# A change to a kernel

A Trainium2 kernel in Tile. Each change is traced through the code before it is run; then its result is given, and at the end why.

## The inputs

From the reference program:

~~~python
D_MODEL = 1024
BATCH = 1
SEQ = 512
DEPTH = 2
N_META = 16
CHUNK = 128
PAD_FRONT = (-N_META) % CHUNK
RET_HEADS = 4
RET_QK_DIM = D_MODEL // 8
RET_V_DIM = 2 * RET_QK_DIM
RET_QK_W = RET_HEADS * RET_QK_DIM
RET_V_W = RET_HEADS * RET_V_DIM
CONV_CH = D_MODEL
CONV_WIDTH = 31
MIX_IN_EVEN = 2 * RET_QK_W + 2 * RET_V_W + 2 * CONV_CH
MIX_OUT_EVEN = RET_V_W + CONV_CH
RET_DECAY_OFFSET = 5.0
ROPE_BASE = 10000.0
SB_HEADS = 16
SB_HEAD_DIM = D_MODEL // SB_HEADS
D_FF = 4 * D_MODEL
EPS = 1e-6
N_EVEN = (DEPTH + 1) // 2
N_ODD = DEPTH // 2
kernel_name = "hybrid_retention_conformer_stickbreaking_trunk"
_first_inputs = setup_inputs
_drawn_inputs = setup_inputs
def setup_inputs(seed: int = 0) -> dict:
    key = jax.random.key(seed)
    ks = jax.random.split(key, 17)
    nrm = lambda kk, shape, s: jax.random.normal(kk, shape, jnp.float32) * s
    return {
        "x": nrm(ks[0], (BATCH, SEQ, D_MODEL), 1.0),
        "meta": nrm(ks[1], (N_META, D_MODEL), 1.0),
        "norm_mix_g": 1.0 + nrm(ks[2], (DEPTH, D_MODEL), 0.02),
        "norm_mlp_g": 1.0 + nrm(ks[3], (DEPTH, D_MODEL), 0.02),
        "even_w_in": nrm(ks[4], (N_EVEN, D_MODEL, MIX_IN_EVEN), D_MODEL ** -0.5),
        "even_ret_gn_g": 1.0 + nrm(ks[5], (N_EVEN, RET_HEADS, RET_V_DIM), 0.02),
        "even_conv_w": nrm(ks[6], (N_EVEN, CONV_WIDTH, CONV_CH), CONV_WIDTH ** -0.5),
        "even_conv_b": nrm(ks[7], (N_EVEN, CONV_CH), 0.01),
        "even_conv_ln_g": 1.0 + nrm(ks[8], (N_EVEN, CONV_CH), 0.02),
        "even_conv_ln_b": nrm(ks[9], (N_EVEN, CONV_CH), 0.01),
        "even_w_out": nrm(ks[10], (N_EVEN, MIX_OUT_EVEN, D_MODEL), MIX_OUT_EVEN ** -0.5),
        "odd_w_qkv": nrm(ks[11], (N_ODD, D_MODEL, 3 * D_MODEL), D_MODEL ** -0.5),
        "odd_q_norm_g": 1.0 + nrm(ks[12], (N_ODD, SB_HEAD_DIM), 0.02),
        "odd_k_norm_g": 1.0 + nrm(ks[13], (N_ODD, SB_HEAD_DIM), 0.02),
        "odd_w_o": nrm(ks[14], (N_ODD, D_MODEL, D_MODEL), D_MODEL ** -0.5),
        "mlp_w1": nrm(ks[15], (DEPTH, D_MODEL, D_FF), D_MODEL ** -0.5),
        "mlp_w2": nrm(ks[16], (DEPTH, D_FF, D_MODEL), D_FF ** -0.5),
    }
def setup_inputs(seed=0):
    import zlib
    import numpy as np
    out = dict(_first_inputs(seed))
    spreads = {}
    factors = {'norm_mlp_g': 2.674,
     'even_ret_gn_g': 6.556,
     'even_conv_b': 6.871,
     'even_conv_ln_g': 5.792,
     'even_conv_ln_b': 8.0,
     'odd_q_norm_g': 8.0,
     'odd_k_norm_g': 8.0}
    for name, (base, spread) in spreads.items():
        noise = np.random.default_rng([zlib.crc32(name.encode()), seed]).standard_normal(out[name].shape)
        drawn = base * np.exp(spread * noise) if base else spread * noise
        out[name] = __import__('jax').numpy.asarray(drawn.astype(out[name].dtype))
    for name, factor in factors.items():
        out[name] = (out[name] * factor).astype(out[name].dtype)
    return out
def setup_inputs(seed=0):
    import zlib
    import numpy as np
    out = dict(_drawn_inputs(seed))
    spreads = {}
    factors = {'even_ret_gn_g': 32.522,
     'even_conv_ln_g': 33.714,
     'even_conv_ln_b': 47.635,
     'odd_q_norm_g': 200.0,
     'odd_k_norm_g': 200.0,
     'norm_mlp_g': 2.932,
     'odd_w_qkv': 4.457,
     'odd_w_o': 4.507}
    for name, (base, spread) in spreads.items():
        noise = np.random.default_rng([zlib.crc32(name.encode()), seed]).standard_normal(out[name].shape)
        drawn = base * np.exp(spread * noise) if base else spread * noise
        out[name] = __import__('jax').numpy.asarray(drawn.astype(out[name].dtype))
    for name, factor in factors.items():
        out[name] = (out[name] * factor).astype(out[name].dtype)
    return out
~~~

## The kernel

This version passes the check below. Parts that the changes do not touch are left out, as marked.

~~~python
import math
from contextlib import ExitStack
import numpy as np
import concourse.bass as bass
import concourse.tile as tile
from concourse import mybir
from concourse._compat import with_exitstack
F32 = mybir.dt.float32
F32R = mybir.dt.float32r
BF16 = mybir.dt.bfloat16
AF = mybir.ActivationFunctionType
ALU = mybir.AluOpType
PSUM = bass.MemoryType.PSUM
P = 128
SEQ = 512
NMETA = 16
T = SEQ + NMETA
HT = T // 2
D = 1024
# ... lines 20 to 25 stand in the diff
PC_NORM = 0
PC_QN = PC_NORM + 4 * NK
PC_KN = PC_QN + 1
PC_CONVW = PC_KN + 1
PC_CONVB = PC_CONVW + NK * TAPS
PC_LNG = PC_CONVB + NK
PC_LNB = PC_LNG + NK
PC_GN = PC_LNB + NK
NPC = PC_GN + NK
CC_ID = 0
CC_ONE = CC_ID + P
CC_BLK = CC_ONE + P
CC_CAUS = CC_BLK + P
CC_COS = CC_CAUS + P
CC_SIN = CC_COS + T
CC_MASK = CC_SIN + T
CC_KDEC = CC_MASK + RH * P
CC_S = CC_KDEC + RH
CC_S2 = CC_S + RH
NCC = CC_S2 + RH
RET_LOGG = [math.log1p(-(2.0 ** (-5.0 - h))) for h in range(RH)]
RET_GC = [math.exp(P * lg) for lg in RET_LOGG]
DBG = None
KA = 6
def unit_order():
    units = []
    for j in range(NK):
        units += [("w_in", 0, 4096 + j * P), ("w_in", 0, 3072 + j * P)]
    for h in range(RH + 1):
        if h < RH:
            units += [("w_in", 0, 512 + h * P), ("w_in", 0, h * P)]
            units += [("w_in", 0, 1024 + h * 256 + e * P) for e in range(2)]
        if h > 0:
            units += [("w_in", 0, 2048 + (h - 1) * 256 + e * P) for e in range(2)]
    for part in range(2):
        units += [("w_out", part * D, m * P) for m in range(NK)]
    units += mlp_units(0)
    for p in range(8):
        units += [("w_qkv", 0, 2 * D + p * P), ("w_qkv", 0, D + p * P), ("w_qkv", 0, p * P)]
# ... lines 65 to 67 left out
    return units
MLP_STEPS = [(1, 0), (1, 1), (2, 0), (1, 2), (2, 1), (1, 3), (2, 2), (2, 3)]
def mlp_units(layer):
    units = []
    for which, c in MLP_STEPS:
        for m in range(NK):
            if which == 1:
                units.append((f"w1_{layer}", 0, c * D + m * P))
            else:
                units.append((f"w2_{layer}", c * D, m * P))
    return units
@with_exitstack
def trunk(ctx, tc, xT, wts, par, con, out):
    nc = tc.nc
    pool = lambda name, **kw: ctx.enter_context(tc.tile_pool(name=name, **kw))
    cp = pool("const", bufs=1)
    wp = pool("wts", bufs=2)
    sp = pool("small", bufs=2)
# ... lines 86 to 137 stand in the diff
    def new_set(pl, tag, name):
        return [
            (pl.tile([P, T], F32R, tag=f"{tag}h{k}", name=f"{name}h{k}"),
             pl.tile([P, T], F32R, tag=f"{tag}l{k}", name=f"{name}l{k}"))
            for k in range(NK)
        ]
    def split(dst, src, n):
        nc.scalar.copy(dst[0][:, :n], src)
        nc.vector.tensor_tensor(dst[1][:, :n], src, dst[0][:, :n].bitcast(F32), ALU.subtract)
    def split_g(dst, src, g, n):
        nc.scalar.activation(dst[0][:, :n], src, AF.Copy, scale=g)
        nc.vector.scalar_tensor_tensor(
            dst[1][:, :n], src, g, dst[0][:, :n].bitcast(F32), ALU.mult, ALU.subtract)
    class Sum:
        def __init__(self, name, n):
            self.acc, self.name, self.n, self.i = None, name, n, 0
        def add(self, src):
            if self.acc is None:
                self.acc = src
                return
            new = sp.tile([P, T], F32, tag="sum", name=f"{self.name}s{self.i}")
            self.i += 1
            nc.gpsimd.tensor_tensor(new[:, :self.n], self.acc, src, ALU.add)
            self.acc = new[:, :self.n]
        def total(self, dst, scale, bias=0.0):
# ... lines 163 to 246 stand in the diff
        r = mp2.tile([P, T], F32, tag=name[0] + "r", name=f"{name}r")
        nc.scalar.copy(two(xs[0:64, :]), ps[64:128])
        nc.scalar.copy(two(xs[64:128, :]), ps[0:64])
# ... lines 250 to 257 stand in the diff
        for e in range(2):
            pv = gemm("w_in", setA, T)
# ... lines 260 to 382 stand in the diff
                if which == 1:
                    hid[c] = new_set(*(mine if c % 2 == 0 else (pl, "C")), f"hid{layer}{c}")
                    for m in range(NK):
                        ps = gemm(f"w1_{layer}", x, n)
                        r = pt2.tile([P, T], F32, tag="r", name=f"r{layer}{c}{m}")[:, :n]
                        q = pt2.tile([P, T], F32, tag="q", name=f"q{layer}{c}{m}")[:, :n]
                        nc.vector.scalar_tensor_tensor(v2(r, n), ps, 0.0, v2(rb[:, :n], n), ALU.max, ALU.mult)
                        dh, dl = hid[c][m]
                        nc.scalar.activation(dh[:, :n], r, AF.Square)
                        nc.scalar.activation(q, r, AF.Square)
                        nc.vector.tensor_tensor(dl[:, :n], q, dh[:, :n].bitcast(F32), ALU.subtract)
                elif c < 3:
                    residual(f"w2_{layer}", hid[c], n)
                else:
                    res = after(hid[c])
        return res
    setE = None
    def after0(x):
        nonlocal setE
        setE = new_set(act, "B", "x2")
        return residual("w2_0", x, T, 1, setE, "n2")
    s = mlp(0, setD, s, T, (actA, "A"), after0)
    if DBG:
        DBG("h_l0", h)
    rb, e2 = rstd(s, "n2", True)
# ... lines 408 to 418 stand in the diff
    blk = ca[:, CC_BLK:CC_BLK + P]
    caus = ap1.tile([P, P], BF16, name="caus")
    nc.vector.tensor_copy(caus, ca[:, CC_CAUS:CC_CAUS + P])
    idb = ap1.tile([P, P], BF16, name="idb")
    nc.vector.tensor_copy(idb, ident)
    Eb = [ap1.tile([P, T - P * q], F32, name=f"E{q}") for q in range(NQ)]
    for q in range(NQ):
        nc.gpsimd.memset(Eb[q][:, 0:1], 1.0)
    Wm = [ap1.tile([P, NQ, 2, MW], F32, name=f"Wm{b}") for b in range(2)]
    vT = ap1.tile([P, T + MW], F32, name="vT")
    nc.gpsimd.memset(vT[:, T:], 0.0)
    KQ = [256, 256, 384, 512]
    wTh = [ap1.tile([P, KQ[k]], F32R, name=f"wTh{k}") for k in range(4)]
    wTl = [ap1.tile([P, KQ[k]], F32R, name=f"wTl{k}") for k in range(4)]
    mTh = ap1.tile([P, SEQ], F32R, name="mTh")
    mTl = ap1.tile([P, SEQ], F32R, name="mTl")
    vm = [ap1.tile([P, 2, 2, 64], F32R, name=f"vm{b}") for b in range(2)]
    for t in (wTh[0][:, P:], wTl[0][:, P:], mTh, mTl, vm[0], vm[1]):
# ... lines 437 to 439 left out
    oT = [ap1.tile([P, SEQ], F32, name=f"oT{p}") for p in range(8)]
    def gemm_parts(what, x, n, ks=range(NK), w=None):
        hi, lo, at = w or (*weights(what), 0)
        state["part"] = state.get("part", 0) + 1
        width = HT if n == T else SEQ
        parts = []
        for hf in range(n // width):
            ps = pqk.tile([P, 512], F32, tag="qk", name=f"qk{state['part']}_{hf}")
            parts.append((slice(hf * width, hf * width + width), ps[:, :width]))
        for i, k in enumerate(ks):
            xh, xl = x[k]
            for t, (a, b) in enumerate(((hi, xh), (hi, xl), (lo, xh))):
                for sl, ps in parts:
                    nc.tensor.matmul(ps, a[:, at + i, :], b[:, sl], start=(i == 0 and t == 0), stop=(i == len(ks) - 1 and t == 2))
        return parts
    def bank(name, tag="at", bufs=None):
        return pat.tile([P, 512], F32, tag=tag, name=name, bufs=bufs)
    pe = bank("pe2", "qs", 1)
    for q in range(NQ):
        nc.tensor.matmul(pe[:, q:q + 1], s.acc[:, q * P:(q + 1) * P], ones[:, 0:1], start=True, stop=True)
    e2t = ap1.tile([P, NQ, 2], F32, name="e2t")
    for a in range(2):
        nc.vector.tensor_scalar(e2t[:, :, a], pe[:, :NQ], EPS / D, EPS * EPS, ALU.mult, ALU.add)
    def queries(p):
        (_, ps), = gemm_parts("w_qkv", setE, SEQ)
        raw = sp.tile([P, T], F32, tag="sum", name=f"qraw{p}")[:, :SEQ]
# ... lines 466 to 472 left out
        sq = sp.tile([P, T], F32, tag="sq", name=f"qsq{p}")[:, :SEQ]
        nc.scalar.activation(sq, pq, AF.Square)
        xv = ap2.tile([P, NQ, 2], F32, tag="qxv", name=f"qxv{p}")
# ... lines 476 to 483 left out
        ys = ap2.tile([P, 2, NQ, 2], F32, tag="qs", name=f"qs{p}")
# ... lines 485 to 487 left out
    def keys(p):
        raw = sp.tile([P, T], F32, tag="sum", name=f"kraw{p}")
        xv = ap1.tile([P, T], F32, tag="hxv", name=f"kxv{p}")
        sq = sp.tile([P, T], F32, tag="sq", name=f"ksq{p}")
        parts = gemm_parts("w_qkv", setE, T)
        for sl, ps in parts:
            nc.scalar.copy(raw[:, sl], ps)
        nc.gpsimd.tensor_tensor(sq, raw, raw, ALU.mult)
        for sl, ps in parts:
# ... lines 497 to 506 left out
    def pair_qkv(p):
        for sl, ps in gemm_parts("w_qkv", setE, T):
# ... lines 509 to 511 left out
        pk = bank(f"pv{p}", "qs", 1)
# ... lines 513 to 520 left out
        for a in range(2):
            r = slice(32 * a, 32 * a + NMETA)
            src = pm[r, a * 64:(a + 1) * 64]
# ... lines 524 to 526 left out
        q, ys = queries(p)
        Q2, K2 = [], []
        for a in range(2):
# ... lines 530 to 532 left out
            for hf in range(2):
                dst = slice(64 * hf, 64 * hf + 64)
# ... lines 535 to 539 left out
    def weights_of(p, a, Q2, K2, ys, wm):
        Ws = []
        for q in range(NQ):
# ... lines 543 to 547 left out
            sg = ap2.tile([P, n], F32, tag=f"sp{q}", name=f"sp{p}{a}{q}", bufs=1)
            if q == 0:
                parts = [(0, HT, 0), (HT, HT, 0)]
            else:
                w = max(n, 256)
                parts = [(T - w, w, w - n)]
            off = 0
            for i, (k0, w, skip) in enumerate(parts):
# ... lines 556 to 563 left out
                nc.scalar.activation(sg[:, off:off + m], pz[:, skip:w], AF.Sigmoid, scale=ys[:, 1, q, a:a + 1])
                off += m
            nc.vector.tensor_tensor_scan(E[:, 1:n], kp[:, :n - 1], zero.to_broadcast([P, n - 1]), 1.0, ALU.mult, ALU.add)
            nc.vector.tensor_tensor(W, sg[:, :nx], E[:, :nx], ALU.mult)
            nc.gpsimd.tensor_tensor(wm[:, q, a, :NMETA], sg[:, nx:n], E[:, nx:n], ALU.mult)
            Ws.append(W)
        return Ws
    def values_of(p, a, Ws, vs):
        for kb in (3, 2, 1, 0):
            nq = (kb + 1) * P
            px = bank(f"pw{p}{a}{kb}")
            for q in range(kb + 1):
                nc.tensor.transpose(px[:, q * P:(q + 1) * P], Ws[q][:, (kb - q) * P:(kb - q + 1) * P], ident)
            nc.scalar.copy(wTh[kb][:, :nq], px[:, :nq])
            nc.vector.tensor_tensor(wTl[kb][:, :nq], px[:, :nq], wTh[kb][:, :nq].bitcast(F32), ALU.subtract)
        po = bank(f"po{p}{a}")
        for kb in (3, 2, 1, 0):
            for t, wt in enumerate((wTh, wTl)):
                nc.tensor.matmul(po[:, :KQ[kb]], vs[:, kb, a], wt[kb],
                                 start=(kb == 3 and t == 0), stop=False)
        return po
    def pair(p, Q2, K2, ys, vs, vmt):
        wm = Wm[p % 2]
        po = []
        for a in range(2):
            Ws = weights_of(p, a, Q2, K2, ys, wm)
            po.append(values_of(p, a, Ws, vs))
        pm = bank(f"pmt{p}")
        for q in range(NQ):
            nc.tensor.transpose(pm[:2 * MW, q * P:(q + 1) * P], wm[:, q], ident)
        nc.scalar.copy(mTh[:2 * MW], pm[:2 * MW])
        nc.vector.tensor_tensor(mTl[:2 * MW], pm[:2 * MW], mTh[:2 * MW].bitcast(F32), ALU.subtract)
        for a in range(2):
            for t, wt in enumerate((mTh, mTl)):
                nc.tensor.matmul(po[a], vmt[:, a], wt, start=False, stop=(t == 1))
            me, other = slice(64 * a, 64 * a + 64), slice(64 * (1 - a), 64 * (1 - a) + 64)
            tmp = ap2.tile([P, SEQ], F32, tag="otmp", name=f"otmp{p}{a}", bufs=1)
            nc.scalar.copy(tmp[me], po[a][other])
            nc.vector.tensor_tensor(oT[p][me], po[a][me], tmp[me], ALU.add)
    for p in range(8):
        pair(p, *pair_qkv(p))
    setO = new_set(act, "B", "oS")
    for p in range(8):
        split(setO[p], oT[p], SEQ)
    for m in range(NK):
        (_, ps), = gemm_parts("w_oa", setO, SEQ, range(KA))
# ... lines 610 to 616 stand in the diff
    for m in range(NK):
        if m % (NK // kb) == 0:
            w = weights("w_ob")
        (_, ps), = gemm_parts("w_ob", setO, SEQ, range(KA, NK), (*w, m % (NK // kb) * kb))
        nc.vector.tensor_tensor(h[m][:, :SEQ], ps, h[m][:, :SEQ], ALU.add)
# ... lines 622 to 628 stand in the diff
            nc.vector.tensor_tensor(h[m][:, :SEQ], ps, h[m][:, :SEQ], ALU.add)
            nc.sync.dma_start(out[m], h[m][:, :SEQ])
    mlp(1, setF, s, SEQ, (act, "B"), after1)
    poolA.close()
    psum.close()
    assert state["unit"] == len(order)
def constants():
    f = np.float32
    c = np.zeros((P, NCC), f)
    half = 64
    inv = (f(10000.0) ** (-np.arange(half, dtype=f) / f(half))).astype(f)
    pos = (639 - np.arange(T)).astype(f)
    ang = (inv[:, None] * pos[None, :]).astype(f).astype(np.float64)
    c[:, CC_COS:CC_COS + T] = np.concatenate([np.cos(ang), np.cos(ang)])
    c[:, CC_SIN:CC_SIN + T] = np.concatenate([-np.sin(ang), np.sin(ang)])
    i = np.arange(P, dtype=np.float64)
    for hd, lg in enumerate(RET_LOGG):
        m = np.where(i[:, None] >= i[None, :], np.exp(lg * i)[:, None], 0.0) * P ** -0.5
# ... lines 647 to 655 left out
def layout(x, meta, norm_mix_g, norm_mlp_g, even_w_in, even_ret_gn_g, even_conv_w, even_conv_b,
# ... lines 657 to 660 left out
    xT = np.ascontiguousarray(tok.T.reshape(NK, P, T))
    mats = {"w_in": a(even_w_in)[0], "w_out": a(even_w_out)[0], "w_qkv": a(odd_w_qkv)[0], "w_o": a(odd_w_o)[0]}
    for layer in range(2):
        mats[f"w1_{layer}"] = a(mlp_w1)[layer]
        mats[f"w2_{layer}"] = a(mlp_w2)[layer]
    order = unit_order()
    wts = np.empty((len(order), P, NK, P), np.float32)
    for u, (name, r, c) in enumerate(order):
        if name == "w_ob":
            kb = NK - KA
            m = mats["w_o"][r:, c:c + D // kb].reshape(kb, P, NK // kb, P)
            wts[u] = m.transpose(1, 2, 0, 3).reshape(P, NK, P)
        else:
            wts[u] = mats["w_o" if name == "w_oa" else name][r:r + D, c:c + P].reshape(NK, P, P).transpose(1, 0, 2)
    cols = lambda v: a(v).reshape(-1, NK, P).transpose(2, 0, 1).reshape(P, -1)
    par = np.concatenate([
# ... lines 677 to 698 left out
~~~

## The check

Each version is built for the chip and then run in the instruction-level simulator with its race detector on. The run must end, and the outputs must be finite and agree with the reference within bounds. A version can fail by a data race, a semaphore race, a deadlock, NaN or inf, wrong values, a read of memory that it has not written, or a refusal by the build. The simulator fills memory that was never written with NaN and refuses most reads of bytes that still belong to an earlier tile. Tile gives a tile its slot at its first write; tiles of one tag take their slots in the order in which the code first writes them, while other ready work may be reordered; a deadlock over slots is found when the kernel is built.

## Change 1, to the kernel above

~~~diff
--- before.py
+++ after.py
@@ -20,6 +20,11 @@
 NK = D // P
 DFF = 4 * D
 TAPS = 31
+TAS = [2,3,3,4,4,5,5,5]
+TAP = .68
+WAIT = 2
+LW = (3,3)
+CAP = 2
 EPS = 1e-6
 RH = 4
 SBH = 16
@@ -86,52 +91,94 @@
     act = pool("act", bufs=1)
     def psums():
         st = ExitStack()
-        return (st, st.enter_context(tc.tile_pool(name="pmm", bufs=2, space=PSUM)),
-                st.enter_context(tc.tile_pool(name="pax", bufs=3, space=PSUM)),
-                st.enter_context(tc.tile_pool(name="pst", bufs=1, space=PSUM)))
-    psum, pmm, pax, pst = psums()
+        return (st, st.enter_context(tc.tile_pool(name="pmm", bufs=2, space=PSUM, reuse_waits="tile")),
+                st.enter_context(tc.tile_pool(name="pax", bufs=4, space=PSUM, reuse_waits="tile")))
+    psum, pmm, pax = psums()
+    pt = cp.tile([P, PC_CONVW], F32, name="pt")
     ca = cp.tile([P, CC_COS], F32, name="ca")
-    nc.scalar.dma_start(ca, con[:, :CC_COS])
-    pt = cp.tile([P, PC_CONVW], F32, name="pt")
-    nc.scalar.dma_start(pt, par[:, :PC_CONVW])
     ident = ca[:, CC_ID:CC_ID + P]
     ones = ca[:, CC_ONE:CC_ONE + P]
     col = lambda c: pt[:, c:c + 1]
     mcol = lambda c: ptm[:, c - PC_CONVW:c - PC_CONVW + 1]
     h = [act.tile([P, T], F32, name=f"h{m}") for m in range(NK)]
-    for m in range(NK):
-        nc.sync.dma_start(h[m], xT[m])
     state = {"unit": 0}
     order = unit_order()
-    WB = 3
-    def weights(what):
+    raws, ready = [], []
+    def load():
+        u = len(raws)
+        raws.append(wp.tile([P, NK, P], F32, tag="raw", name=f"raw{u}", bufs=2))
+        nc.sync.dma_start(raws[u], wts[u])
+    def prepare():
         u = state["unit"]
-        assert order[u][0] == what, (order[u], what)
+        if u == len(order):
+            return
         state["unit"] = u + 1
-        raw = wp.tile([P, NK, P], F32, tag="raw", name=f"raw{u}", bufs=3)
-        nc.sync.dma_start(raw, wts[u])
-        hi = wp.tile([P, NK, P], F32R, tag="whi", name=f"whi{u}", bufs=2)
-        lo = wp.tile([P, NK, P], F32R, tag="wlo", name=f"wlo{u}", bufs=2)
-        nc.scalar.copy(hi, raw)
-        eng = nc.gpsimd if u < 34 else nc.vector
-        eng.tensor_tensor(lo, raw, hi.bitcast(F32), ALU.subtract)
+        if u == len(raws):
+            load()
+        hi = wp.tile([P, NK, P], F32R, tag="whi", name=f"whi{u}", bufs=3)
+        lo = wp.tile([P, NK, P], F32R, tag="wlo", name=f"wlo{u}", bufs=3)
+        nc.scalar.copy(hi, raws[u])
+        eng = nc.gpsimd if 3 <= u < 48 else nc.vector
+        eng.tensor_tensor(lo, raws[u], hi.bitcast(F32), ALU.subtract)
+        if eng is nc.vector:
+            between.spent(1.1)
+        ready.append((order[u][0], hi, lo))
+    def weights(what, ahead=True):
+        name, hi, lo = ready.pop(0)
+        assert name == what, (name, what)
+        if ahead:
+            prepare()
         return hi, lo
     def two(ap):
         return ap.rearrange("p (a b) -> p a b", a=2)
-    def gemm(what, x, n, ks=range(NK)):
-        hi, lo = weights(what)
+    class Between:
+        def __init__(self):
+            self.chains, self.fill, self.left, self.put_off = [], None, 0.0, []
+        def later(self, us, op, *args):
+            self.put_off.append((us, op, args))
+        def step(self, us=1.36):
+            self.left += us
+            late, self.put_off = self.put_off, []
+            for chain in list(self.chains):
+                took = next(chain, self)
+                if took is self:
+                    self.chains.remove(chain)
+                elif took:
+                    self.left += took[0] - took[1]
+            for took, op, args in late:
+                op(*args)
+                self.left -= took
+            self.left = min(self.left, CAP)
+            while self.fill and self.left > 0:
+                took = next(self.fill, None)
+                if took is None:
+                    break
+                self.left -= took
+        def spent(self, us):
+            self.left -= us
+        def finish(self):
+            for g in self.chains + [self.fill] * (self.fill is not None):
+                for _ in g:
+                    pass
+            self.chains, self.fill = [], None
+            for _, op, args in self.put_off:
+                op(*args)
+            self.put_off = []
+    between = Between()
+    def products(ps, w, k, x, first, last):
+        hi, lo = w
+        for t, (a, b) in enumerate(((hi, x[0]), (hi, x[1]), (lo, x[0]))):
+            for sl, p in ps:
+                nc.tensor.matmul(p, a[:, k, :], b[:, sl], start=(first and t == 0), stop=(last and t == 2))
+    def gemm(what, x, n):
+        w = weights(what)
         ps = pmm.tile([P, 2, 512], F32, tag="mm", name=f"mm{state['unit']}")
-        halves = [(0, HT), (1, HT)] if n == T else [(0, SEQ)]
-        w = HT if n == T else SEQ
-        last = len(ks) - 1
-        for i, k in enumerate(ks):
-            xh, xl = x[k]
-            for t, (a, b) in enumerate(((hi, xh), (hi, xl), (lo, xh))):
-                for hf, _ in halves:
-                    nc.tensor.matmul(
-                        ps[:, hf, :w], a[:, k, :], b[:, hf * w:hf * w + w],
-                        start=(i == 0 and t == 0), stop=(i == last and t == 2),
-                    )
+        width = HT if n == T else SEQ
+        halves = [(slice(i * width, i * width + width), ps[:, i, :width]) for i in range(n // width)]
+        for k in range(NK):
+            products(halves, w, k, x[k], k == 0, k == NK - 1)
+            if k % 2:
+                between.step()
         return ps[:, :, :HT] if n == T else ps[:, 0, :SEQ]
     def v2(ap, n):
         return two(ap) if n == T else ap
@@ -163,84 +210,213 @@
             w = HT if self.n == T else SEQ
             for hf in range(self.n // w):
                 sl = slice(hf * w, hf * w + w)
-                ps = pst.tile([P, 512], F32, tag="st", name=f"{self.name}ps{hf}")[:, :w]
+                ps = pax.tile([P, 512], F32, tag="ax", name=f"{self.name}ps{hf}")[:, :w]
                 nc.tensor.matmul(ps, ones, self.acc[:, sl], start=True, stop=True)
                 nc.vector.tensor_scalar(dst[:, sl], ps, scale, bias, ALU.mult, ALU.add)
     def square(src, n, name):
         sq = sp.tile([P, T], F32, tag="sq", name=name)
-        nc.scalar.square(sq[:, :n], src) if hasattr(nc.scalar, "square") else nc.scalar.activation(sq[:, :n], src, AF.Square)
+        nc.scalar.activation(sq[:, :n], src, AF.Square)
         return sq[:, :n]
+    def rsqrt_table(y, t, xv):
+        nc.scalar.activation(y, xv, AF.Abs_reciprocal_sqrt)
+        nc.scalar.activation(t, y, AF.Square)
+    def rsqrt_newton(y, t, xv):
+        nc.vector.scalar_tensor_tensor(t, t, -0.5, xv, ALU.mult, ALU.mult)
+        nc.vector.scalar_tensor_tensor(y, t, 1.5, y, ALU.add, ALU.mult)
     def rsqrt(dst, xv, shape, name, pl=None, tag="rs"):
         full = [P, shape[1]] if shape[1] < SEQ else [P, T]
-        y0 = dst
         t = (pl or sp).tile(full, F32, tag=f"{tag}t", name=f"{name}t", bufs=1)[:, :shape[1]]
-        nc.scalar.activation(y0, xv, AF.Abs_reciprocal_sqrt)
-        nc.scalar.activation(t, y0, AF.Square)
-        nc.vector.scalar_tensor_tensor(t, t, -0.5, xv, ALU.mult, ALU.mult)
-        nc.vector.scalar_tensor_tensor(dst, t, 1.5, y0, ALU.add, ALU.mult)
-    def rstd(sums, name, scaled=False, pl=None):
+        rsqrt_table(dst, t, xv)
+        rsqrt_newton(dst, t, xv)
+    def rstd(sums, name, scaled=False, pl=None, tag="rb"):
         n = sums.n
         xv = sp.tile([P, T], F32, tag="xv", name=f"{name}xv", bufs=1)
         sums.total(xv, 1.0 / D, EPS)
-        rb = (pl or sp).tile([P, T], F32, tag="rb", name=f"{name}rb", bufs=1)
+        rb = (pl or sp).tile([P, T], F32, tag=tag, name=f"{name}rb", bufs=1)
         rsqrt(rb[:, :n], xv[:, :n], [P, n], name)
         if scaled:
             nc.vector.tensor_scalar(xv[:, :n], xv[:, :n], EPS, None, ALU.mult)
             return rb, xv
         return rb
+    def residual(what, x, n, norm=None, xset=None, name="", keep=True):
+        s = Sum(name, n) if norm is not None else None
+        for m in range(NK):
+            ps = gemm(what, x, n)
+            nc.vector.tensor_tensor(v2(h[m][:, :n], n), ps, v2(h[m][:, :n], n), ALU.add)
+            if norm is not None:
+                split_g(xset[m], h[m][:, :n], col(PC_NORM + norm * NK + m), n)
+                s.add(square(h[m][:, :n], n, f"{name}q{m}"))
+        return s
     poolA = ExitStack()
-    actA = poolA.enter_context(tc.tile_pool(name="actA", bufs=1))
+    actA = poolA.enter_context(tc.tile_pool(name="actA", bufs=1, reuse_waits="tile"))
     mix = ExitStack()
-    mp = mix.enter_context(tc.tile_pool(name="mix", bufs=1))
-    mp2 = mix.enter_context(tc.tile_pool(name="mix2", bufs=2))
+    mp = mix.enter_context(tc.tile_pool(name="mix", bufs=1, reuse_waits="tile"))
+    mp2 = mix.enter_context(tc.tile_pool(name="mix2", bufs=2, reuse_waits="tile"))
     ctm = mp.tile([P, NCC - CC_COS], F32, name="ctm")
-    nc.scalar.dma_start(ctm, con[:, CC_COS:])
     ptm = mp.tile([P, NPC - PC_CONVW], F32, name="ptm")
-    nc.scalar.dma_start(ptm, par[:, PC_CONVW:])
     ct = lambda c, n=1: ctm[:, c - CC_COS:c - CC_COS + n]
+    HW = T + TAPS - 1
+    hdn = [mp.tile([P, HW], F32, name=f"hdn{j}") for j in range(NK)]
     setA = new_set(actA, "A", "xn")
+    setB = new_set(act, "B", "og")
+    engines = {nc.tensor.engine, nc.vector.engine, nc.scalar.engine, nc.gpsimd.engine}
+    manual = ExitStack()
+    manual.enter_context(tc.manual_schedule(engines=engines))
+    warm = cp.tile([P, 1], F32, name="warm")
+    nc.vector.memset(warm, 1.0)
+    nc.scalar.activation(warm, warm, AF.Abs_reciprocal_sqrt)
+    for j in range(NK):
+        nc.gpsimd.memset(hdn[j][:, T:], 0.0)
+    nc.sync.dma_start(pt, par[:, :PC_CONVW])
+    load()
+    for m in range(NK):
+        nc.sync.dma_start(h[m], xT[m])
+        if m == 0:
+            load()
+    nc.sync.dma_start(ca, con[:, :CC_COS])
+    load()
+    nc.sync.dma_start(ptm, par[:, PC_CONVW:])
+    nc.sync.dma_start(ctm, con[:, CC_COS:])
+    prepare()
     s = Sum("n0", T)
+    ws, ps01 = [], []
     for m in range(NK):
         split_g(setA[m], h[m], col(PC_NORM + m), T)
-        s.add(square(h[m], T, f"n0q{m}"))
+        if m == 0:
+            prepare()
+            for i in range(2):
+                ws.append(weights("w_in", False))
+                ps = pmm.tile([P, 2, 512], F32, tag="mm", name=f"mm0_{i}")
+                ps01.append((ps, [(slice(f * HT, f * HT + HT), ps[:, f, :HT]) for f in range(2)]))
+        if m % 2:
+            sq = mp2.tile([P, T], F32, tag="kr", name=f"n0q{m}")
+            nc.vector.tensor_tensor(sq, h[m], h[m], ALU.mult)
+        else:
+            sq = mp2.tile([P, T], F32, tag="qr", name=f"n0q{m}")
+            nc.scalar.activation(sq, h[m], AF.Square)
+        s.add(sq)
+        for w, (_, halves) in zip(ws, ps01):
+            products(halves, w, m, setA[m], m == 0, m == NK - 1)
+    prepare()
+    prepare()
     rb0 = rstd(s, "n0")
-    HW = T + TAPS - 1
-    hdn = [mp.tile([P, HW], F32, name=f"hdn{j}") for j in range(NK)]
+    ysum = Sum("ys", T)
+    gated_in = []
     def conv(j):
-        acc = [mp2.tile([P, T], F32, tag=f"acc{e}", name=f"acc{j}_{e}", bufs=1) for e in range(2)]
+        x = hdn[j]
         tap = lambda s: mcol(PC_CONVW + j * TAPS + TAPS - 1 - s)
-        nc.vector.tensor_scalar(acc[0], hdn[j][:, 0:T], tap(0), mcol(PC_CONVB + j), ALU.mult, ALU.add)
-        nc.vector.tensor_scalar(acc[1], hdn[j][:, 1:1 + T], tap(1), None, ALU.mult)
-        for s in range(2, TAPS):
+        acc = [mp2.tile([P, T], F32, tag=f"acc{e}", name=f"acc{j}_{e}", bufs=1) for e in range(3)]
+        TA = TAS[j]
+        side = list(range(TA))
+        for s in range(TA, TAPS):
             a = acc[s % 2]
-            nc.vector.scalar_tensor_tensor(a, hdn[j][:, s:s + T], tap(s), a, ALU.mult, ALU.add)
-        nc.vector.tensor_tensor(hdn[j][:, :T], acc[0], acc[1], ALU.add)
-        ysum.add(hdn[j][:, :T])
-    ysum = Sum("ys", T)
-    BIG = 20000
-    def background(f, *a):
-        keep = tc.cur_priority
-        tc.cur_priority = state.setdefault("bg", keep + BIG)
-        f(*a)
-        state["bg"] = tc.cur_priority
-        tc.cur_priority = keep
-    def normed(ps, name):
-        t = mp2.tile([P, T], F32, tag="xnf", name=name)
-        nc.vector.tensor_tensor(two(t), ps, two(rb0), ALU.mult)
+            if s < TA + 2:
+                nc.vector.tensor_scalar(a, x[:, s:s + T], tap(s), None, ALU.mult)
+            else:
+                nc.vector.scalar_tensor_tensor(a, x[:, s:s + T], tap(s), a, ALU.mult, ALU.add)
+            yield TAP
+            if side and (s - TA) % 5 == 1:
+                e = side.pop(0)
+                if e == 0:
+                    nc.scalar.activation(acc[2], x[:, 0:T], AF.Identity, scale=tap(0), bias=mcol(PC_CONVB + j))
+                    continue
+                t = mp2.tile([P, T], F32, tag="ctap", name=f"ctap{j}_{e}", bufs=1)
+                nc.scalar.activation(t, x[:, e:e + T], AF.Copy, scale=tap(e))
+                nc.gpsimd.tensor_tensor(acc[2], acc[2], t, ALU.add)
+        nc.vector.tensor_tensor(x[:, :T], acc[0], acc[1], ALU.add)
+        nc.gpsimd.tensor_tensor(x[:, :T], x[:, :T], acc[2], ALU.add)
+        ysum.add(x[:, :T])
+        yield TAP
+    def wait(n):
+        for _ in range(n):
+            yield
+    free = []
+    def conv_all():
+        for j in range(NK):
+            while len(gated_in) <= j:
+                yield None
+            yield from conv(j)
+        yield from wait(LW[0])
+        mu = mp2.tile([P, T], F32, tag="ctap", name="mu", bufs=1)
+        ysum.total(mu, 1.0 / D)
+        yield 0.8
+        s = Sum("ln", T)
+        for j in range(NK):
+            y = hdn[j][:, :T]
+            nc.vector.tensor_tensor(y, y, mu, ALU.subtract)
+            s.add(square(y, T, f"lnq{j}"))
+            yield 0.65
+            if j % 2:
+                yield None
+        yield from wait(LW[1])
+        xv = sp.tile([P, T], F32, tag="xv", name="lnxv", bufs=1)
+        s.total(xv, 1.0 / D, EPS)
+        yield 0.8
+        yield None
+        rl = mp2.tile([P, T], F32, tag="acc2", name="lnrb", bufs=1)
+        t = sp.tile([P, T], F32, tag="rst", name="lnt", bufs=1)
+        rsqrt_table(rl, t, xv)
+        yield from wait(2)
+        rsqrt_newton(rl, t, xv)
+        yield 1.4
+        while not free:
+            yield None
+        sets = new_set(actA, "A", "cv")
+        free.append(sets)
+        sg = {}
+        for j in range(NK + 3):
+            if j >= 3:
+                hi, lo = sets[j - 3]
+                nc.vector.tensor_tensor(lo, hdn[j - 3][:, :T], hi.bitcast(F32), ALU.subtract)
+                yield 0.65
+            if 2 <= j < NK + 2:
+                y = hdn[j - 2][:, :T]
+                nc.vector.tensor_tensor(y, y, sg.pop(j - 2), ALU.mult)
+                nc.scalar.copy(sets[j - 2][0], y)
+                yield 0.65
+            if j < NK:
+                y = hdn[j][:, :T]
+                sg[j] = mp2.tile([P, T], F32, tag=("acc0", "acc1", "sg")[j % 3], name=f"lsg{j}", bufs=1 + j % 3 // 2)
+                nc.vector.tensor_tensor(y, y, rl, ALU.mult)
+                nc.scalar.activation(sg[j], y, AF.Sigmoid, scale=mcol(PC_LNG + j), bias=mcol(PC_LNB + j))
+                nc.gpsimd.tensor_scalar(y, y, mcol(PC_LNG + j), mcol(PC_LNB + j), ALU.mult, ALU.add)
+                yield 0.65
+            yield None
+    def normed(parts, name):
+        t = mp2.tile([P, T], F32, tag="xnf", name=name, bufs=1)
+        for sl, ps in parts:
+            v = (lambda x: two(x)) if sl.stop - sl.start == T else (lambda x: x)
+            nc.vector.tensor_tensor(v(t[:, sl]), ps, v(rb0[:, sl]), ALU.mult)
+        between.spent(0.65)
         return t
-    for j in range(NK):
-        nc.gpsimd.memset(hdn[j][:, T:], 0.0)
-        t = normed(gemm("w_in", setA, T), f"gt{j}")
+    whole = lambda ps: [(slice(0, T), ps)]
+    def gate(j, parts):
+        t = normed(parts, f"gt{j}")
         sg = mp2.tile([P, T], F32, tag="sg", name=f"sg{j}")
         nc.scalar.activation(sg, t, AF.Sigmoid)
         nc.gpsimd.tensor_tensor(sg, sg, rb0, ALU.mult)
-        pa = gemm("w_in", setA, T)
-        nc.vector.tensor_tensor(two(hdn[j][:, :T]), pa, two(sg), ALU.mult)
-        background(conv, j)
-    setB = new_set(act, "B", "og")
+        return sg
+    def value(j, ps, sg):
+        nc.vector.tensor_tensor(two(hdn[j][:, :T]), ps, two(sg), ALU.mult)
+        gated_in.append(j)
+        between.spent(0.65)
+    w = weights("w_in", False)
+    halves = [(slice(f * HT, f * HT + HT), pax.tile([P, 512], F32, tag="ax", name=f"mm2_{f}")[:, :HT]) for f in range(2)]
+    for k in range(NK):
+        products(halves, w, k, setA[k], k == 0, k == NK - 1)
+    v2d = lambda i: ps01[i][0][:, :, :HT]
+    value(0, v2d(1), gate(0, whole(v2d(0))))
+    prepare()
+    sg = gate(1, halves)
+    between.fill = conv_all()
+    value(1, gemm("w_in", setA, T), sg)
     cos, sin = ct(CC_COS, T), ct(CC_SIN, T)
-    for t in (cos, sin):
-        nc.gpsimd.tensor_tensor(t, t, rb0, ALU.mult)
+    for j in range(2, NK):
+        sg = gate(j, whole(gemm("w_in", setA, T)))
+        value(j, gemm("w_in", setA, T), sg)
+        if j in (2, 3):
+            t = (cos, sin)[j - 2]
+            nc.gpsimd.tensor_tensor(t, t, rb0, ALU.mult)
     CH = [(512, 16), (384, P), (256, P), (128, P), (0, P)]
     def rotary(ps, name):
         xs = mp2.tile([P, T], F32, tag="rox", name=f"{name}x")
@@ -250,8 +426,9 @@
         nc.vector.tensor_tensor(two(r), ps, two(cos), ALU.mult)
         nc.gpsimd.tensor_tensor(xs, xs, sin, ALU.mult)
         nc.gpsimd.tensor_tensor(r, r, xs, ALU.add)
+        between.spent(0.65)
         return r
-    def projected(hd):
+    def head(hd):
         kr = rotary(gemm("w_in", setA, T), f"k{hd}")
         qr = rotary(gemm("w_in", setA, T), f"q{hd}")
         vt = []
@@ -260,123 +437,122 @@
             v = mp2.tile([P, T], F32, tag=f"vT{e}", name=f"vT{hd}_{e}", bufs=1)
             nc.vector.tensor_tensor(two(v), pv, two(rb0), ALU.mult)
             vt.append(v)
-        return kr, qr, vt
+            between.spent(0.65)
+        between.chains.append(retention(hd, kr, qr, vt))
+    held = {}
     def retention(hd, kr, qr, vt):
+        yield from wait(2)
         kdec = ct(CC_KDEC + hd)
         mask = ct(CC_MASK + hd * P, P)
         mv = mp2.tile([P, 5, 2], F32, tag="mv", name=f"mv{hd}", bufs=2)
         nc.gpsimd.memset(mv, 1.0)
         os_ = []
-        Pst = None
-        for c, (c0, n) in enumerate(CH):
-            cs = slice(c0, c0 + n)
-            pv = pax.tile([P, 512], F32, tag="ax", name=f"pv{hd}_{c}")
-            for e in range(2):
-                nc.tensor.transpose(pv[:n, e * P:(e + 1) * P], vt[e][:, cs], ident)
-            nc.tensor.transpose(pv[:n, 2 * P:3 * P], kr[:, cs], ident)
-            vk = mp2.tile([P, 2 * P], F32, tag="vk", name=f"vk{hd}_{c}")
-            nc.scalar.copy(vk[:n], pv[:n, :2 * P])
-            kt = mp2.tile([P, P], F32, tag="kt", name=f"kt{hd}_{c}")
-            nc.scalar.activation(kt[:n], pv[:n, 2 * P:3 * P], AF.Copy, scale=kdec[:n])
-            po = pax.tile([P, 512], F32, tag="ax", name=f"po{hd}_{c}")
-            nc.tensor.matmul(po[:n, 256:256 + n], kr[:, cs], qr[:, cs], start=True, stop=True)
-            st = mp2.tile([P, P], F32, tag="st", name=f"st{hd}_{c}")
-            nc.vector.tensor_tensor(st[:n, :n], po[:n, 256:256 + n], mask[:n, :n], ALU.mult)
-            nc.tensor.matmul(po[:n, :256], st[:n, :n], vk[:n], start=True, stop=Pst is None)
-            if Pst is not None:
-                nc.tensor.matmul(po[:n, :256], qr[:, cs], Pst, start=False, stop=True)
-            bs = mp2.tile([P, 6], F32, tag="bs", name=f"bs{hd}_{c}")
-            nc.vector.bn_stats(bs[:n], po[:n, :256])
-            nc.vector.bn_aggr(mv[:n, c, :], bs[:n])
-            o = mp2.tile([P, 256], F32, tag=f"o{c}", name=f"o{hd}_{c}", bufs=1)
-            nc.scalar.copy(o[:n], po[:n, :256])
-            os_.append(o)
-            if c < 4:
-                pk = pax.tile([P, 512], F32, tag="ax", name=f"pk{hd}_{c}")
-                nc.tensor.matmul(pk[:, :256], kt[:n], vk[:n], start=True, stop=True)
-                new = mp2.tile([P, 256], F32, tag="P", name=f"P{hd}_{c}")
-                if Pst is None:
-                    nc.vector.tensor_copy(new, pk[:, :256])
-                else:
-                    nc.vector.scalar_tensor_tensor(new, Pst, RET_GC[hd], pk[:, :256], ALU.mult, ALU.add)
-                Pst = new
-        return mv, os_
-    def gated(hd, mv, os_):
-        gs = []
-        for e in range(2):
-            t = normed(gemm("w_in", setA, T), f"rgt{hd}_{e}")
-            sg = mp2.tile([P, T], F32, tag="sg", name=f"rsg{hd}_{e}")
-            nc.scalar.activation(sg, t, AF.Sigmoid)
-            g = mp2.tile([P, T], F32, tag=f"gs{e}", name=f"gs{hd}_{e}", bufs=1)
-            nc.vector.scalar_tensor_tensor(g, t, mcol(PC_GN + 2 * hd + e), sg, ALU.mult, ALU.mult)
-            gs.append(g)
+        Pst = old = None
+        for c in range(len(CH) + 1):
+            if c < len(CH):
+                c0, n = CH[c]
+                cs = slice(c0, c0 + n)
+                pv = pax.tile([P, 512], F32, tag="ax", name=f"pv{hd}_{c}")
+                nc.tensor.matmul(pv[:n, 384:384 + n], kr[:, cs], qr[:, cs], start=True, stop=True)
+                for e in range(2):
+                    nc.tensor.transpose(pv[:n, e * P:(e + 1) * P], vt[e][:, cs], ident)
+                nc.tensor.transpose(pv[:n, 2 * P:3 * P], kr[:, cs], ident)
+                st = mp2.tile([P, P], F32, tag="st", name=f"st{hd}_{c}")
+                nc.vector.tensor_tensor(st[:n, :n], pv[:n, 384:384 + n], mask[:n, :n], ALU.mult)
+                vk = mp2.tile([P, 2 * P], F32, tag="vk", name=f"vk{hd}_{c}")
+                nc.scalar.copy(vk[:n], pv[:n, :2 * P])
+                kt = mp2.tile([P, P], F32, tag="kt", name=f"kt{hd}_{c}")
+                nc.scalar.activation(kt[:n], pv[:n, 2 * P:3 * P], AF.Copy, scale=kdec[:n])
+                new = cs, n, st, vk, kt
+            if old:
+                cs, n, st, vk, kt = old
+                b = c - 1
+                po = pax.tile([P, 512], F32, tag="ax", name=f"po{hd}_{b}")
+                nc.tensor.matmul(po[:n, :256], st[:n, :n], vk[:n], start=True, stop=Pst is None)
+                if Pst is not None:
+                    nc.tensor.matmul(po[:n, :256], qr[:, cs], Pst, start=False, stop=True)
+                if b < 4:
+                    nc.tensor.matmul(po[:, 256:], kt[:n], vk[:n], start=True, stop=True)
+                    st_ = mp2.tile([P, 256], F32, tag="P", name=f"P{hd}_{b}")
+                    if Pst is None:
+                        nc.vector.tensor_copy(st_, po[:, 256:])
+                    else:
+                        nc.vector.scalar_tensor_tensor(st_, Pst, RET_GC[hd], po[:, 256:], ALU.mult, ALU.add)
+                    Pst = st_
+                bs = mp2.tile([P, 6], F32, tag="bs", name=f"bs{hd}_{b}")
+                nc.vector.bn_stats(bs[:n], po[:n, :256])
+                nc.vector.bn_aggr(mv[:n, b, :], bs[:n])
+                o = mp2.tile([P, 256], F32, tag=f"o{b}", name=f"o{hd}_{b}")
+                nc.scalar.copy(o[:n], po[:n, :256])
+                os_.append(o)
+            old = new
+            yield 1.7, 1.2
+            yield from wait(WAIT - 1)
         sc = ct(CC_S + hd)
         sc2 = ct(CC_S2 + hd)
         xv = mp2.tile([P, 5], F32, tag="gxv", name=f"gxv{hd}")
         nc.vector.tensor_scalar(xv, mv[:, :, 1], sc2, EPS, ALU.mult, ALU.add)
         rs = mp2.tile([P, 5], F32, tag="grs", name=f"grs{hd}")
-        rsqrt(rs, xv, [P, 5], f"gn{hd}", mp2, "gn")
+        t = mp2.tile([P, 5], F32, tag="gnt", name=f"gnt{hd}")
+        rsqrt_table(rs, t, xv)
+        yield 0, 0.1
+        yield None
+        rsqrt_newton(rs, t, xv)
         nc.vector.tensor_scalar(rs, rs, sc, None, ALU.mult)
         for c, (c0, n) in enumerate(CH):
             nc.vector.tensor_scalar(os_[c][:n], os_[c][:n], mv[:n, c, 0:1], rs[:n, c:c + 1], ALU.subtract, ALU.mult)
+        yield 0, 2.2
+        yield None
+        held[hd] = os_
+    def gating(hd):
         for e in range(2):
-            es = slice(e * P, (e + 1) * P)
-            pt_ = pax.tile([P, 512], F32, tag="ax", name=f"pt{hd}_{e}")
-            px_ = pax.tile([P, 512], F32, tag="ax", name=f"px{hd}_{e}")
-            for c, (c0, n) in enumerate(CH):
-                d = px_[:, :NMETA] if c == 0 else pt_[:, c0:c0 + P]
-                nc.tensor.transpose(d, os_[c][:n, es], ident[:n, :n])
-            og = mp2.tile([P, T], F32, tag="xnf", name=f"og{hd}_{e}")
-            nc.vector.tensor_tensor(og[:, :SEQ], pt_, gs[e][:, :SEQ], ALU.mult)
-            nc.vector.tensor_tensor(og[:, SEQ:], px_[:, :NMETA], gs[e][:, SEQ:], ALU.mult)
-            split(setB[2 * hd + e], og, T)
-    def conv_norm():
-        mu = mp2.tile([P, T], F32, tag="mu", name="mu", bufs=1)
-        ysum.total(mu, 1.0 / D)
-        s = Sum("ln", T)
-        for j in range(NK):
-            y = hdn[j][:, :T]
-            nc.vector.tensor_tensor(y, y, mu, ALU.subtract)
-            s.add(square(y, T, f"lnq{j}"))
-        return rstd(s, "ln", pl=mp2)
-    held = None
-    for hd in range(RH + 1):
-        kqv = projected(hd) if hd < RH else None
-        if hd == RH - 1:
-            rl = conv_norm()
-        if held:
-            gated(hd - 1, *held)
-        held = retention(hd, *kqv) if kqv else None
+            t = normed(whole(gemm("w_in", setA, T)), f"rgt{hd}_{e}")
+            sg = mp2.tile([P, T], F32, tag="sg", name=f"rsg{hd}_{e}")
+            nc.scalar.activation(sg, t, AF.Sigmoid)
+            g = mp2.tile([P, T], F32, tag="gs", name=f"gs{hd}_{e}")
+            between.later(0.7, nc.vector.scalar_tensor_tensor, g, t, mcol(PC_GN + 2 * hd + e), sg, ALU.mult, ALU.mult)
+            between.chains.append(gated(hd, e, g))
+    def gated(hd, e, g):
+        yield None
+        while hd not in held:
+            yield None
+        es = slice(e * P, (e + 1) * P)
+        px_ = pax.tile([P, 512], F32, tag="ax", name=f"px{hd}_{e}")
+        pt_ = pax.tile([P, 512], F32, tag="ax", name=f"pt{hd}_{e}")
+        for c, (c0, n) in enumerate(CH):
+            d = px_[:, :NMETA] if c == 0 else pt_[:, c0:c0 + P]
+            nc.tensor.transpose(d, held[hd][c][:n, es], ident[:n, :n])
+        nc.vector.tensor_tensor(g[:, :SEQ], pt_, g[:, :SEQ], ALU.mult)
+        nc.vector.tensor_tensor(g[:, SEQ:], px_[:, :NMETA], g[:, SEQ:], ALU.mult)
+        hi, lo = setB[2 * hd + e]
+        nc.scalar.copy(hi, g)
+        between.later(0.65, nc.vector.tensor_tensor, lo, g, hi.bitcast(F32), ALU.subtract)
+        yield 0.6, 0.8
+    head(0)
+    head(1)
+    gating(0)
+    head(2)
+    gating(1)
+    head(3)
+    gating(2)
+    gating(3)
+    free.append(True)
+    def plus(m, ps):
+        nc.vector.tensor_tensor(two(h[m]), ps, two(h[m]), ALU.add)
+        between.spent(0.65)
     for m in range(NK):
-        ps = gemm("w_out", setB, T)
-        nc.vector.tensor_tensor(two(h[m]), ps, two(h[m]), ALU.add)
-    setC = new_set(actA, "A", "cv")
-    for j in range(NK):
-        y = hdn[j][:, :T]
-        sg = mp2.tile([P, T], F32, tag="sg", name=f"lsg{j}")
-        tt = mp2.tile([P, T], F32, tag="xnf", name=f"ltt{j}")
-        nc.vector.tensor_tensor(y, y, rl, ALU.mult)
-        nc.scalar.activation(sg, y, AF.Sigmoid, scale=mcol(PC_LNG + j), bias=mcol(PC_LNB + j))
-        nc.gpsimd.tensor_scalar(tt, y, mcol(PC_LNG + j), mcol(PC_LNB + j), ALU.mult, ALU.add)
-        nc.vector.tensor_tensor(tt, tt, sg, ALU.mult)
-        split(setC[j], tt, T)
-    def residual(what, x, n, norm=None, xset=None, name="", keep=True):
-        s = Sum(name, n) if norm is not None else None
-        for m in range(NK):
-            ps = gemm(what, x, n)
-            nc.vector.tensor_tensor(v2(h[m][:, :n], n), ps, v2(h[m][:, :n], n), ALU.add)
-            if norm is not None:
-                split_g(xset[m], h[m][:, :n], col(PC_NORM + norm * NK + m), n)
-                s.add(square(h[m][:, :n], n, f"{name}q{m}"))
-        return s
+        plus(m, gemm("w_out", setB, T))
+    between.finish()
+    setC = free[1]
     setD = new_set(act, "B", "x1")
     s = residual("w_out", setC, T, 2, setD, "n1")
+    manual.close()
     mix.close()
     if DBG:
         DBG("h_mix0", h)
     def mlp(layer, x, s, n, mine, after):
         rb = rstd(s, f"m{layer}")
-        with tc.tile_pool(name=f"mlp{layer}", bufs=1) as pl, tc.tile_pool(name=f"mlpt{layer}", bufs=2) as pt2:
+        with tc.tile_pool(name=f"mlp{layer}", bufs=1, reuse_waits="tile") as pl, tc.tile_pool(name=f"mlpt{layer}", bufs=2, reuse_waits="tile") as pt2:
             hid = {}
             res = None
             for which, c in MLP_STEPS:
@@ -408,11 +584,11 @@
     poolA.close()
     psum.close()
     att = ExitStack()
-    ap1 = att.enter_context(tc.tile_pool(name="att1", bufs=1))
-    ap2 = att.enter_context(tc.tile_pool(name="att2", bufs=2))
+    ap1 = att.enter_context(tc.tile_pool(name="att1", bufs=1, reuse_waits="tile"))
+    ap2 = att.enter_context(tc.tile_pool(name="att2", bufs=2, reuse_waits="tile"))
     attp = ExitStack()
-    pqk = attp.enter_context(tc.tile_pool(name="pqk", bufs=3, space=PSUM))
-    pat = attp.enter_context(tc.tile_pool(name="pat", bufs=4, space=PSUM))
+    pqk = attp.enter_context(tc.tile_pool(name="pqk", bufs=3, space=PSUM, reuse_waits="tile"))
+    pat = attp.enter_context(tc.tile_pool(name="pat", bufs=4, space=PSUM, reuse_waits="tile"))
     NQ, MW = 4, 32
     zero = ap1.tile([P, 1], F32, name="zero")
     nc.gpsimd.memset(zero, 0.0)
@@ -610,7 +786,7 @@
         nc.vector.tensor_tensor(h[m][:, :SEQ], ps, h[m][:, :SEQ], ALU.add)
     att.close()
     poolA = ExitStack()
-    actA = poolA.enter_context(tc.tile_pool(name="actA", bufs=1))
+    actA = poolA.enter_context(tc.tile_pool(name="actA", bufs=1, reuse_waits="tile"))
     setF = new_set(actA, "A", "x3")
     s = Sum("n3", SEQ)
     kb = NK - KA
@@ -622,7 +798,7 @@
         split_g(setF[m], h[m][:, :SEQ], col(PC_NORM + 3 * NK + m), SEQ)
         s.add(square(h[m][:, :SEQ], SEQ, f"n3q{m}"))
     attp.close()
-    psum, pmm, pax, pst = psums()
+    psum, pmm, pax = psums()
     def after1(x):
         for m in range(NK):
             ps = gemm("w2_1", x, SEQ)
~~~

### Trace

1. The hunks, in the diff's order.
 - Constants `TAS`, `TAP`, `WAIT = 2`, `LW`, `CAP` are added.
 - Pools: `pst` goes and `pax` gets 4 banks. `raw` has 2 slots, `whi`/`wlo` 3. `prepare()` stages a unit ahead of `weights()`. `Between` interleaves generators into `gemm`.
 - `total` takes its bank from tag `ax`. `rsqrt` is split in two, and `residual` moves up.
 - Layer 0: loads move to sync, `tc.manual_schedule` covers four engines, and units 0 and 1 are multiplied chunk by chunk. `conv` becomes a generator and `conv_all` is a new one, with tags `acc0..2`, `ctap`, `sg`.
 - Retention and `gated` become chains, working on tiles of tags `kr`, `qr`, `vT0/1`, `st`, `vk`, `kt`, `o0..4`, `gs`. Some operations are put off through `between.later`.
 - `w_out` part 0 reads `setB`; the conv half reads `free[1]`.
 - Later pools gain `reuse_waits="tile"`.

2. PSUM size. `pmm` holds 2 tiles of 2 banks and `pax` holds 4 of 1 bank: 8 of 8. The attention pools open after `psum.close()`. Fits.

3. The third `load()` comes before any `prepare()`, with two `raw` slots. Can it lock? raw2 waits for the readers of raw0, which are `nc.scalar.copy(hi, raws[0])` and a Vector subtract (u = 0 is below 3). Before those the engines have only the `warm` memset and activation, and their data is the DMA of raw0, issued earlier. Neither needs `ptm` or `ctm`, traced behind raw2. No cycle.

4. Weight slots at the start. Units 0 and 1 are prepared and popped with `False`; unit 2 takes the third `whi`. Unit 3 takes the slot of unit 0, whose last matmul (m = 7) is already traced. Unit 2 is popped for the gate of j = 1, and then unit 4 is prepared. Each later `gemm` pops one and prepares one. The order k, q, v, v with the gates one head behind matches `unit_order()`.

5. The shapes of `normed`. For `halves` each slice is 264 wide, so `v` is the identity and the PSUM operand is `[P, 264]`. For `whole` the slice is 528 wide and `two` gives `[P, 2, 264]` on each side. They match.

6. Conv taps. j = 0: `TA = 2`, Vector does s = 2..30, with s = 2 and 3 initialising `acc[0]` and `acc[1]`. The side taps pop at s = 3 and 8; the first writes `acc[2]`. j = 7: `TA = 5`, 26 trips, pops at offsets 1, 6, 11, 16, 21, five of five. `acc[2]` is written before its first add. The overwrite of `x[:, :T]` is traced after every tap read, so Tile orders it. All 31 taps are applied.

7. How many steps does a chain need? `gemm` calls `between.step()` after k = 1, 3, 5, 7, so four per matrix. `retention` is called thus:
 - calls 1 and 2 are `wait(2)`;
 - calls 3, 5, 7, 9, 11, 13 run c = 0..5, and the even ones between, up to 14, are `wait(WAIT - 1)`;
 - call 15 makes the table rsqrt, 16 yields None, 17 does Newton and the centring, 18 yields None;
 - call 19 executes `held[hd] = os_`.

8. Suspicion: under a fixed order, does a one-slot `vT` block? Chunk c = 4, the last reader of `vt`, is traced in call 11. In `head(1)` the gemm of the first v ends with step 12, and only then is `vT0` rewritten. One step to spare. For `head(2)`, eight gating steps come between. Closed.

9. The `o{b}` slots. Counting steps from the end of `head(0)`: `held[0]` at 19; `gated(0, 0)` is appended after 20 and works at 22, `gated(0, 1)` at 26. Head 2 writes its first `o0` at 40 + 5 = 45. Head 3 writes at 69, and `gated(1, 1)` is done at 50. Two slots are enough.

10. The last head has no further head behind it. `head(3)` ends at step 64. `gating(2)` makes its calls 1 to 8 (steps 65 to 72), and `gating(3)` makes calls 9 to 16 (steps 73 to 80). The next gemm is `plus(0, gemm("w_out", setB, T))`. No `between.finish()` precedes it; that stands after the eight gemms. So calls 17, 18, 19 and 20 fall after k = 1, 3, 5 and 7 of this gemm.

11. In call 19, after k = 5, `retention(3)` sets `held[3]`. It stands ahead of both `gated(3, e)` in `self.chains`, so both proceed in that step, transposing, multiplying and issuing `nc.scalar.copy(hi, g)` for `setB[6]` and `setB[7]`. The high parts are thus traced just before k = 6.

12. The low parts are `between.later(0.65, nc.vector.tensor_tensor, lo, g, hi.bitcast(F32), ALU.subtract)`. Could that still run within the same step? `late, self.put_off = self.put_off, []` is taken before the chains run, and the loop executes only `late`. The new entries land in the fresh list and run in the following step, call 20, after k = 7.

13. Between the two, `products(halves, w, 6, x[6], ...)` and `products(..., 7, ...)` are traced. At t = 1 each reads `x[1]`, the low tile of `setB[6]` and `setB[7]`, over both halves. Who wrote these bytes under that name? `setB = new_set(act, "B", "og")` is the first set of tag B, and its only low writes are the put-off subtracts, not yet traced for heads 3. A dependency runs from earlier writer to later reader, so here the write would come after the read; nothing makes the matmul wait for it. `manual_schedule` keeps the traced order per engine.

14. Does an earlier pair have the same fault? `setB[0..5]` are done by step 75 at the latest (`gated(2, 1)` at 74, its low part at 75), before step 81. Only pairs 6 and 7 of m = 0 are hit; from m = 1 they are written.

15. The remaining conv tail: `free.append(True)` precedes `free.append(sets)`, so `free[1]` is the set, and `finish()` drains it before use. Its `acc0`, `acc1`, `sg` rotation gives the pending sigmoids of three columns separate slots. Sound.

16. Weighing: the fault of step 13 follows from the fixed trace count, on every schedule. The first `w_out` product is expected to read two low tiles before anything wrote them, which the simulator or builder should report as a read of unwritten memory. A builder refusal for a tile without a slot is the lesser possibility.

Verdict before the run: it reads memory that it has not written, or goes out of bounds (chance of passing: 6 in 100).

### Result

The version read memory that it had not written, or went out of bounds.

~~~text
RuntimeError: Attempt to read data for sbuf tensor ogl6_131 (id: 55) accessed memory that's uninitialized
~~~

## Trying a fix

Step 13 found this: `ogl6` is the low tile of `setB[6]`, and the first `w_out` product reads it before its put-off subtract. A repair must run calls 17 to 20 of head 3 before that gemm; stepping the chains there, unlike `finish()`, leaves the convolution tail interleaved.

~~~diff
--- before.py
+++ after.py
@@ -538,4 +538,6 @@
     gating(3)
     free.append(True)
+    while between.chains or between.put_off:
+        between.step()
     def plus(m, ps):
         nc.vector.tensor_tensor(two(h[m]), ps, two(h[m]), ALU.add)
~~~

The loop should take four steps: Newton, an empty call, `held[3]` with both `gated` chains, then the two low subtracts, after which chains and put-off list are empty. All of `setB` is then written before `w_out` reads it. The four transposed tiles fit the four `ax` banks, and `free` already lets the convolution tail proceed. No space is added. What remains is a later fault that this read hid, such as a race or a wrong value. Chance of passing: 85 in 100.

The patched version passed the check.

The run confirms that stepping the chains until they and the put-off list are empty puts the low writes ahead of their readers; the patched version was not run on a chip. The patch cures the fault. It takes back the interleaving of head 3's last steps with the first `w_out` gemm, where they stood after k = 1, 3, 5 and 7. Another place is `gated`: issuing its low subtract at once would write it before k = 6, so a repair need not run all four steps before that gemm, as the try said it must.

## Why change 1 failed

The deciding rule is in the code: each low tile must be written ahead of the traced matmul that reads it, and a write put off past that point gives the read nothing to wait for. Before the change `split(setB[2 * hd + e], og, T)` wrote both parts together, and every `gated` call stood ahead of the `w_out` loop. On a chip the first output column block would add products of leftover SBUF bytes to `h[0]`, so a run there is harmed too.

The trace in hindsight. Steps 10 to 13 decided it, and the places they count in the gemm hold. The chain of head 3 ends in its call 19; what steps 10 and 12 and the try name call 20 is the `between.step()` after it, which runs the two put-off subtracts. The claim in step 13 that `manual_schedule` keeps the traced order rests on the unprinted builder; the read lacks an earlier write in the trace in any case. The result settles the doubt in step 16 between a builder refusal and a read of unwritten memory. The slot counts of steps 3, 8 and 9 are consistent with the pass of the patched version, which keeps those lines.

To carry over. Where generators are advanced by a fixed number of steps inside a loop that consumes their output, count the calls up to the last write, put-off operations included, and compare that with the index that first reads the item. Do so for every item, and first for the last, which here has the least work behind it.
